# A change to a kernel

A Trainium2 kernel in Tile. Each change is traced through the code before it is run; then its result is given, and at the end why.

## The inputs

From the reference program:

~~~python
D_MODEL = 1024
BATCH = 1
SEQ = 256
DEPTH = 2
GRID_W = 64
CTX_LEN = 256
EPS = 1e-6
NEG_INF = -1e30
CHUNK = 128
SGU_GROUPS = 4
SGU_CH = 128
SGU_WIDTH = SGU_GROUPS * SGU_CH
HEAD_DIM = 64
N_Q_HEADS = 8
N_KV_HEADS = 2
Q_PER_KV = N_Q_HEADS // N_KV_HEADS
ATTN_WIDTH = N_Q_HEADS * HEAD_DIM
KV_WIDTH = N_KV_HEADS * HEAD_DIM
WINDOW = 128
ATTN_BLOCK = 128
ATTN_SCALE = HEAD_DIM ** -0.5
ROPE_BASE = 10000.0
ROPE_FREQS = HEAD_DIM // 4
EVEN_SPLITS = (SGU_WIDTH, 2 * SGU_WIDTH, 2 * SGU_WIDTH + ATTN_WIDTH, 2 * SGU_WIDTH + ATTN_WIDTH + KV_WIDTH)
IN_EVEN = 2 * SGU_WIDTH + ATTN_WIDTH + 2 * KV_WIDTH
MIX_EVEN = SGU_WIDTH + ATTN_WIDTH
D_RNN = 1280
LRU_BLOCKS = 10
LRU_BLOCK = D_RNN // LRU_BLOCKS
CONV_W = 4
CONV_LEFT = 2
LRU_C = 8.0
D_FF = 2816
N_EXPERTS = 8
TOP_K = 2
N_EVEN = (DEPTH + 1) // 2
N_ODD = DEPTH // 2
kernel_name = "hybrid_sgu_swa_rglru_moe_dit_block"
~~~

The reference program's inputs, by name, type and shape:

~~~text
x: float32 [1, 256, 1024]
c: float32 [1, 1024]
ctx: float32 [1, 256, 1024]
c_ctx: float32 [1024]
ada_w_e: float32 [1, 1024, 6144]
ada_b_e: float32 [1, 6144]
norm1_e: float32 [1, 1024]
norm2_e: float32 [1, 1024]
w_in_e: float32 [1, 1024, 1792]
sgu_w: float32 [1, 4, 128, 128]
sgu_b: float32 [1, 4, 128]
attn_sink: float32 [1, 8]
w_out_e: float32 [1, 1024, 1024]
ffn_w1: float32 [1, 1024, 2816]
ffn_w3: float32 [1, 1024, 2816]
ffn_w2: float32 [1, 2816, 1024]
ada_w_o: float32 [1, 1024, 6144]
ada_b_o: float32 [1, 6144]
norm1_o: float32 [1, 1024]
norm2_o: float32 [1, 1024]
w_in_o: float32 [1, 1024, 2560]
conv_w: float32 [1, 4, 1280]
conv_b: float32 [1, 1280]
lru_wa: float32 [1, 2, 10, 128, 128]
lru_ba: float32 [1, 2, 1280]
lru_wx: float32 [1, 2, 10, 128, 128]
lru_bx: float32 [1, 2, 1280]
lru_lambda: float32 [1, 2, 1280]
w_out_o: float32 [1, 1280, 1024]
router_w: float32 [1, 1024, 8]
moe_w1: float32 [1, 8, 1024, 2816]
moe_w3: float32 [1, 8, 1024, 2816]
moe_w2: float32 [1, 8, 2816, 1024]
final_norm: float32 [1024]
~~~

## The kernel

This version passes the check below. Parts that the changes do not touch are left out, as marked.

~~~python
import math
from contextlib import ExitStack
import numpy as np
import concourse.bass as bass
import concourse.tile as tile
from concourse import mybir
from concourse._compat import with_exitstack
from concourse.bass import ds
F32 = mybir.dt.float32
F32R = mybir.dt.float32r
I32 = mybir.dt.int32
U32 = mybir.dt.uint32
# ... lines 13 to 16 left out
P = 128
D = 1024
KT = D // P
NT = 4
# ... lines 21 to 23 left out
NB = 10
# ... lines 25 to 31 left out
C_ONE = C_LT + 128
C_SLOT = C_ONE + 128
C_E8 = C_SLOT + 128
C_TOT = C_E8 + 8
C_MASK = C_TOT
C_COS = C_MASK + 256
C_SIN = C_COS + 256
C_ID = C_SIN + 256
C_ALL = C_ID + 128
def shape_constants():
    c = np.zeros((P, C_ALL), np.float32)
    c[:, C_ID:C_ID + 128] = np.eye(P)
# ... lines 44 to 56 left out
    for p in range(P):
        dd = p % 64
        axis, half, f = dd // 32, (dd // 16) % 2, dd % 16
        ang = (pos[axis] * freqs[f]).astype(np.float32)
        c[p, C_COS:C_COS + 256] = np.cos(ang)
        c[p, C_SIN:C_SIN + 256] = np.sin(ang) * (1.0 if half else -1.0)
    c[:, C_SLOT:C_SLOT + 128] = i[None, :]
    c[:, C_E8:C_E8 + 8] = np.arange(8)
    return c
class Stream:
    def __init__(self, nc, units, slots, hslots, tag):
        self.nc, self.units, self.slots, self.hslots, self.tag = nc, units, slots, hslots, tag
        self.halves = [(i, j) for i, u in enumerate(units) if u["cut"] for j in range(2)]
# ... lines 70 to 77 stand in the diff
                return
            pool, tag = pool
            t = pool.tile([P, 2048], F32, tag=tag, name=f"raw{self.tag}{i}")
            for dst, src in self.units[i]["parts"](t):
                self.nc.sync.dma_start(dst, src)
            self.rt[i] = t
            self.n_dma += 1
    def pump(self):
        self.pump_dma()
        while self.n_split < len(self.halves):
            i, j = self.halves[self.n_split]
            pool, before = self.hslots(self.n_split)
            if i >= self.n_dma or pool is None or before is not None and before >= self.n_used:
                return
            h, l = [pool.tile([P, 1024], F32R, tag=k, name=f"{k}{self.tag}{i}{j}") for k in ("wh", "wl")]
            for hv, lv, src in self.units[i]["cut"](h, l, self.rt[i], j):
                sp = (self.nc.scalar.copy(hv, src),
                      self.nc.vector.tensor_tensor(lv, src, hv.bitcast(F32), op=ALU.subtract))
                if self.behind:
                    self.behind(*sp)
            self.hl[i, j] = (h, l)
            self.n_split += 1
            if j == 1:
                del self.rt[i]
                self.freed.add(i)
                self.pump_dma()
    def get(self, *keys, n=1, pump=True):
        self.n_used += self.cur
        self.cur = n
        if pump:
            self.pump()
        r = []
        for _ in range(n):
            i = self.n_get
            assert self.units[i]["key"] in keys, (self.units[i]["key"], keys)
            r.append(self.hl.pop((i, self.n_half)))
            self.n_half += 1
            if self.n_half == 2:
                self.n_half, self.n_get = 0, i + 1
        return r if n > 1 else r[0]
    def get_raw(self, key):
        i = self.n_get
        assert self.units[i]["key"] == key, (self.units[i]["key"], key)
# ... lines 121 to 124 left out
        return self.rt.pop(i)
    def done_raw(self):
        self.freed.add(self.n_get - 1)
# ... lines 128 to 130 left out
def by_columns(h, l, r, j):
    src = r.rearrange("p (k f) -> p k f", k=8)[:, :, 128 * j:128 * j + 128]
    return [tuple(t.rearrange("p (k f) -> p k f", k=8) for t in (h, l)) + (src,)]
def kunit(key, w, k0, nk, c0, ncol, cut=by_rows):
    def parts(t):
        dst = t[:, :nk * ncol].rearrange("p (k f) -> p k f", k=nk)
        src = w[k0 * P:(k0 + nk) * P, c0:c0 + ncol].rearrange("(k p) f -> p k f", p=P)
        return [(dst, src)]
# ... lines 139 to 141 left out
def views(hl, nk):
    return tuple(t.rearrange("p (k f) -> p k f", k=nk) for t in hl)
@with_exitstack
def tile_block(ctx, tc, a, out):
    nc = tc.nc
    V, S, T = nc.vector, nc.scalar, nc.tensor
    HALF_FF = D_FF // 256
    GW = [512] * 5 + [256]
    units = []
    we, wo = a["ada_w_e"][0], a["ada_w_o"][0]
    def ada_units(name, w, n):
        for u in range(2):
            units.append(kunit((name, n, u), w, 4 * u, 4, 512 * n, 512, None))
    def q_cut(h, l, r, j):
        src = r.rearrange("p (k a h d) -> p k a h d", k=4, a=2, h=4)[:, 2 * j:2 * j + 2]
        hv, lv = [t.rearrange("p (k h a d) -> p k h a d", k=2, h=4, a=2) for t in (h, l)]
        return [(hv[:, :, :, i], lv[:, :, :, i], src[:, :, i]) for i in range(2)]
    def woe_unit(u):
        w = a["w_out_e"][0]
        def parts(t):
            r = []
            for c in range(2):
                for i in range(2):
                    r0 = 512 + 256 * i + 64 * (2 * u + c)
                    r.append((t[64 * i:64 * i + 64, D * c:D * c + D], w[r0:r0 + 64, :]))
            return r
        return dict(key=("woe", 2 + u), parts=parts, cut=by_rows)
    def lru_unit(b):
        def parts(t):
            r = []
            for d in range(2):
                for j, w in enumerate((a["lru_wa"][0], a["lru_wx"][0])):
                    o = 256 * (2 * d + j)
                    r.append((t[:, o:o + 256].rearrange("p (h f) -> p h f", h=2),
                              w[d, 2 * b:2 * b + 2].rearrange("h p f -> p h f")))
            return r
        return dict(key=("lru", b), parts=parts, cut=None)
    def moe_p_units(e, g, w1, w3):
        r = []
        for nm, w in (("m1", w1), ("m3", w3)):
            if GW[g] == 512:
                r += [kunit((nm, e, g, u), w, 4 * u, 4, 512 * g, 512) for u in range(2)]
            else:
                r.append(kunit((nm, e, g, 0), w, 0, 8, 512 * g, 256))
        return r
    def moe_o_units(e, g, w2):
        return [kunit(("m2", e, g, u), w2, 4 * g + 2 * u, 2, 0, D) for u in range(GW[g] // 256)]
# ... lines 189 to 208 stand in the diff
            units += [cunit(("f1", g), f1, 256 * g), cunit(("f3", g), f3, 256 * g)]
            ada_units("ao", wo, AO[g])
        if g > 0:
            units.append(kunit(("f2", g - 1), f2, 2 * (g - 1), 2, 0, D))
    ada_units("ao", wo, AO[HALF_FF])
    ODD = [("gate", 0), ("gate", 1), ("rec", 0), ("gate", 2), ("lru", 0), ("rec", 1), ("rec", 2), ("lru", 1), ("gate", 3), ("rec", 3), ("lru", 2), ("rec", 4), ("lru", 3), ("gate", 4), ("lru", 4)]
    for k, b in ODD:
        units.append(lru_unit(b) if k == "lru" else cunit((k, b), wio, (D_RNN if k == "rec" else 0) + 256 * b))
    WHOLE = 3
    units += [kunit(("woo", b), a["w_out_o"][0], 2 * b, 2, 0, D, by_rows if b >= WHOLE else None)
              for b in range(NB // 2)]
    n_dense = len(units)
    steps = [(e, g) for e in range(NE) for g in range(6)]
    for k in range(len(steps) + 1):
        if k < len(steps):
            e, g = steps[k]
            units += moe_p_units(e, g, m1[e], m3[e])
        if k > 0:
            e, g = steps[k - 1]
            units += moe_o_units(e, g, m2[e])
# ... lines 229 to 231 left out
    cp = ctx.enter_context(tc.tile_pool(name="const", bufs=1))
    small = ctx.enter_context(tc.tile_pool(name="small", bufs=2))
    rawp = ctx.enter_context(tc.tile_pool(name="raw", bufs=NRAW))
    hlp = ctx.enter_context(tc.tile_pool(name="hl", bufs=HA))
    pp = ctx.enter_context(tc.tile_pool(name="ps", bufs=1, space=PSUM))
    ctr = [0]
    def nm(s):
        ctr[0] += 1
        return f"{s}_{ctr[0]}"
    def bank(tag, bufs):
        return pp.tile([P, 512], F32, tag=tag, bufs=bufs, name=nm(tag))
    def mm():
        return bank("mm", 4)
    def tr():
        return bank("tr", 2)
# ... lines 247 to 250 left out
    def mm3(dst, aH, aL, bH, bL, start, stop):
        T.matmul(dst, aH, bH, start=start, stop=False)
        T.matmul(dst, aH, bL, start=False, stop=False)
        return T.matmul(dst, aL, bH, start=False, stop=stop)
    rawB, hlB = [], []
    def slots(i):
# ... lines 257 to 260 left out
        before = i - NRAW_MOE if m >= NRAW_MOE else None
# ... lines 262 to 265 left out
        return (lp, "xn"), before
    h_dense = 2 * sum(u["cut"] is not None for u in units[:n_dense])
# ... lines 268 to 278 left out
    st = Stream(nc, units, slots, hslots, "")
    CT = cp.tile([P, C_TOT], F32, name="CT")
    ident = cp.tile([P, P], F32, name="ident")
    VT = cp.tile([P, 3, P], F32, name="VT")
    AB = cp.tile([P, 2, 2, 2, KT], F32, name="AB")
    Xl = cp.tile([P, 2, D], F32, name="Xl")
    gates = {}
    gates["ao", 5, 0] = cp.tile([P, D], F32, name="gate_o5")
    rwA = cp.tile([P, KT, NE], F32, name="rwA")
    lgB, cnt_p = [cp.tile([P, NE], F32, name=k) for k in ("lgB", "cntp")]
    G, M, M1, M2, pos, lg, mx, mf = [cp.tile([P, 2, NE], F32, name=k)
                                     for k in ("G", "M", "M1", "M2", "pos", "lg", "mxr", "mfr")]
# ... lines 291 to 296 stand in the diff
        return lp.tile(shape, dt, tag=tag, name=nm(tag))
    esA = ctx.enter_context(ExitStack())
    cpA = esA.enter_context(tc.tile_pool(name="constA", bufs=1))
    gates["ao", 2, 0] = cpA.tile([P, D], F32, name="gate_o2")
    rw = cpA.tile([P, KT, NE], F32, name="rw")
    esG = esA.enter_context(ExitStack())
    gpE = esG.enter_context(tc.tile_pool(name="gateE", bufs=1))
    Xc = gpE.tile([P, 2, D], F32, name="Xc")
    act = cpA.tile([P, KT, 32], F32, name="act")
    def xt(t):
        return Xl[:, t, :] if t < 2 else Xc[:, t - 2, :]
    def ada_mm(name, n):
        p = po()
        for u in range(2):
            w = st.get_raw((name, n, u)).rearrange("p (k f) -> p k f", k=4)
            for g in range(4):
                T.matmul(p[32 * g:32 * g + 32, :], act[:, 4 * u + g, :], w[:, g, :],
                         start=(u == 0), stop=(u == 1))
            st.done_raw()
        s = gpE.tile([P, 512], F32, tag="adas", bufs=2, name=nm("adas"))
        V.tensor_copy(s, p)
        return s
    def ada_fin(name, n, s, streams=(0, 1)):
        layer = 0 if name == "ae" else 1
        sec, half = n // 2, n % 2
        if sec in (2, 5):
            sl = slice(512 * half, 512 * half + 512)
            for s_ in streams:
                g = gates[name, sec, s_]
                p = tr()
                T.matmul(p, CT[:, C_SELB + 128 * s_:C_SELB + 128 * s_ + 128], s, start=True, stop=True)
                V.tensor_tensor(g[:, sl], p, g[:, sl], op=ALU.add)
            return
        p = tr()
        for j in range(4):
            T.matmul(p[:, 2 * j:2 * j + 2], s[:, 128 * j:128 * j + 128], CT[:, C_SEL2:C_SEL2 + 2],
                     start=True, stop=True)
        which, c0 = sec // 3, 4 * half
        bias = VT[:, layer, 8 * sec + c0:8 * sec + c0 + 4]
        pv = p[:, 0:8].rearrange("p (j s) -> p s j", s=2)
        for s_ in range(2):
            if sec % 3 == 0:
                V.tensor_tensor(AB[:, which, s_, 1, c0:c0 + 4], pv[:, s_], bias, op=ALU.add)
            else:
                t = small.tile([P, 4], F32, tag="adat", name=nm("adat"))
                V.tensor_tensor(t, pv[:, s_], bias, op=ALU.add)
                nrm = VT[:, layer, 48 + 8 * which + c0:48 + 8 * which + c0 + 4]
                V.scalar_tensor_tensor(AB[:, which, s_, 0, c0:c0 + 4], t, 1.0, nrm, op0=ALU.add, op1=ALU.mult)
    def gate_init(name, sec, streams, after):
        ab = a["ada_b_e" if name == "ae" else "ada_b_o"]
        for s_ in streams:
            if (name, sec, s_) not in gates:
                gates[name, sec, s_] = gpE.tile([P, D], F32, tag="gate", bufs=4, name=nm("gate"))
            g = gates[name, sec, s_]
            V.tensor_copy(g[:, 0:1], after)
            nc.scalar.dma_start(g, bcast_row(ab[0, sec * D:(sec + 1) * D], D))
    def rstd_of(ss, n, scale, tag):
        v, q, r, t = [small.tile([P, n], F32, tag=tag + c, name=nm(tag + c)) for c in "vqrt"]
        V.tensor_scalar(v, ss, scale, EPS, op0=ALU.mult, op1=ALU.add)
        root = S.activation(q, v, AF.Sqrt)
        V.reciprocal(r, q)
        V.tensor_tensor(t, v, r, op=ALU.mult)
        V.tensor_tensor(t, t, r, op=ALU.mult)
        V.tensor_scalar(t, t, -0.5, 1.5, op0=ALU.mult, op1=ALU.add)
        V.tensor_tensor(r, r, t, op=ALU.mult)
        rstd_of.root = root
        return r
    def stat(t, ss, junk):
        S.activation(junk, xt(t), AF.Square, accum_out=ss[:, t:t + 1])
    def new_ss():
        return small.tile([P, NT], F32, tag="ss", name=nm("ss"))
    def scale_rows(s_, ss, xn):
        r = rstd_of(ss[:, 2 * s_:2 * s_ + 2], 2, 1.0 / D, "nr")
        for i in range(2):
            V.tensor_scalar(xn[:, i, :], xt(2 * s_ + i), r[:, i:i + 1], None, op0=ALU.mult)
    def mod_T(xn, s_, which, c2, t):
        p = tr()
        for j in range(2):
            for i in range(2):
                c = 2 * c2 + j
                T.transpose(p[:, 256 * j + 128 * i:256 * j + 128 * i + 128], xn[:, i, c * P:c * P + P], ident)
        for j in range(2):
            c = 2 * c2 + j
            S.activation(t[:, j], p[:, 256 * j:256 * j + 256], AF.Identity,
# ... lines 381 to 386 stand in the diff
            for c2 in range(KT // 2):
                t = ht().rearrange("p (j f) -> p j f", j=2)
                mod_T(xn, s_, which, c2, t)
                cs = slice(256 * s_, 256 * s_ + 256)
                hs = hH[:, 2 * c2:2 * c2 + 2, cs]
                V.tensor_copy(hs, t)
                V.tensor_tensor(hL[:, 2 * c2:2 * c2 + 2, cs], t, hs.bitcast(F32), op=ALU.subtract)
    def h_tiles():
        return big("hH", [P, KT, 512], F32R), big("hL", [P, KT, 512], F32R)
    def ws_pair(key, hH, hL, evac, n=512, apart=False):
        def prod(w, p, ts):
            wH, wL = views(w, 8)
            for k in range(KT):
                mm3(p[:, ts], wH[:, k, :], wL[:, k, :], hH[:, k, ts], hL[:, k, ts], k == 0, k == KT - 1)
        if apart:
            w, p = st.get(key, n=2), [mm(), mm()]
            for s_ in range(2):
                for j in range(2):
                    prod(w[j], p[j], slice(256 * s_, 256 * s_ + 256))
# ... lines 406 to 408 left out
        for j in range(2):
            w, p = st.get(key), mm()
            prod(w, p, slice(0, n))
            evac(j, p)
    def resid(name, sec, t, half, p):
        sl = slice(512 * half, 512 * half + 512)
        tmp = cpA.tile([P, 512], F32, tag="rtmp", bufs=2, name=nm("rtmp"))
        V.tensor_tensor(tmp, p, gates[name, sec, t // 2][:, sl], op=ALU.mult)
        return V.tensor_tensor(xt(t)[:, sl], xt(t)[:, sl], tmp, op=ALU.add)
    def router():
        def ab_cols(k):
            return AB[:, 1, 0, k, :, None].to_broadcast([P, KT, NE])
        V.tensor_tensor(rwA, rw, ab_cols(0), op=ALU.mult)
        V.tensor_tensor(rw, rw, ab_cols(1), op=ALU.mult)
        p = po()
        for k in range(KT):
# ... lines 425 to 452 stand in the diff
            load_rows(50, 2, a["lru_ba"][0].rearrange("d (r f) -> (d r) f", f=P))
# ... lines 454 to 488 stand in the diff
            if pend:
# ... lines 490 to 495 stand in the diff
            sw = sp.tile([P, 4, P], F32, name="sw")
            nc.scalar.dma_start(sw, a["sgu_w"][0].rearrange("g p q -> p g q"))
            sb = sp.tile([P, 4, P], F32, name="sb")
            nc.scalar.dma_start(sb.rearrange("p g q -> p (g q)"), bcast_row(a["sgu_b"][0], 512))
            sk = sp.tile([P, 8], F32, name="sk")
# ... lines 501 to 535 stand in the diff
                    bs = small.tile([P, 6], F32, tag="bs", name=nm("bs"))
                    V.bn_stats(bs, vg[:, t, P * g:P * g + P])
                    V.bn_aggr(mv[:, 4 * t + g, :], bs)
            rs = rstd_of(mv[:, :, 1], 16, 1.0, "sg")
            for t in range(NT):
                for g in range(4):
                    j = 4 * t + g
                    V.tensor_scalar(vg[:, t, P * g:P * g + P], vg[:, t, P * g:P * g + P], mv[:, j, 0:1],
                                    rs[:, j:j + 1], op0=ALU.subtract, op1=ALU.mult)
            def rope(dst, p):
                sh = sp.tile([P, 256], F32, tag="rsh", bufs=2, name=nm("rsh"))
                V.stream_shuffle(sh, p[:, 0:256], SWAP16)
                V.tensor_tensor(dst[:, 0:256], p[:, 0:256], cos, op=ALU.mult)
                V.tensor_tensor(sh, sh, sin, op=ALU.mult)
                V.tensor_tensor(dst[:, 0:256], dst[:, 0:256], sh, op=ALU.add)
                S.copy(dst[:, 256:512], p[:, 256:512])
            kT = sp.tile([P, 512], F32, name="kT")
            vT = sp.tile([P, 512], F32, tag="pt", bufs=5, name="vT")
            def ev(j, p):
                if j == 0:
                    rope(kT, p)
# ... lines 557 to 563 stand in the diff
                wH, wL = views(st.get(("q", u // 2)), 2)
                for c in range(4):
                    cs = slice(P * c, P * c + P)
                    for k in range(2):
# ... lines 568 to 574 stand in the diff
                T.transpose(p[:, P * t:P * t + P], vT[:, P * t:P * t + P], ident)
            V.tensor_copy(vv, p.rearrange("p (t f) -> p t f", t=NT))
            swT = sp.tile([P, 4, P], F32, name="swT")
            p = tr()
            for g in range(4):
                T.transpose(p[:, P * g:P * g + P], sw[:, g, :], ident)
            S.copy(swT, p.rearrange("p (t f) -> p t f", t=4))
            for c in range(4):
                rope(qT[:, c], pq[c])
            xH, xL = hH, hL
            def sgu(g):
                p = po()
                for t in range(NT):
                    T.matmul(p[:, P * t:P * t + P], vg[:, t, P * g:P * g + P], swT[:, g, :], start=True, stop=True)
                m = ht().rearrange("p (t f) -> p t f", t=NT)
                V.tensor_tensor(m, p.rearrange("p (t f) -> p t f", t=NT),
                                sb[:, g, None, :].to_broadcast([P, NT, P]), op=ALU.add)
                mf = m.rearrange("p t f -> p (t f)")
                V.tensor_tensor(mf, mf, uT[:, g, :], op=ALU.mult)
                V.tensor_copy(xH[:, g, :], mf)
                V.tensor_tensor(xL[:, g, :], mf, xH[:, g, :].bitcast(F32), op=ALU.subtract)
            combos = [(c, i, t) for c in range(4) for i in range(2) for t in range(NT)]
            sc_t, pr_t, pt_t, ob = {}, {}, {}, {}
            def scores(j):
                c, i, t = combos[j]
                rw = slice(64 * i, 64 * i + 64)
                k0 = 0 if t < 2 else 256
                n = 512 - k0
                p = mm()
                T.matmul(p[:, :n], qT[rw, c, P * t:P * t + P], kT[rw, k0:512], start=True, stop=(t >= 2))
                if t < 2:
                    off = P - P * t
                    T.matmul(p[:, off:off + P], ident, CE[:, P * t:P * t + P],
                             start=False, stop=True)
                sc_t[j] = p
            def soft(j):
# ... lines 611 to 613 left out
                p = sc_t.pop(j)
                mx = small.tile([P, 4], F32, tag="mx", bufs=4, name=nm("mx"))
                V.tensor_reduce(mx[:, 0:1], p[:, :n], axis=AX.X, op=ALU.max)
                V.tensor_scalar(mx[:, 1:2], mx[:, 0:1], -0.125, nsk[:, h:h + 1], op0=ALU.mult, op1=ALU.min)
                pr = sp.tile([P, 512], F32, tag="pt", bufs=5, name=nm("pr"))
                S.activation(mx[:, 3:4], sk[:, h:h + 1], AF.Exp, bias=mx[:, 1:2], scale=1.0)
                S.activation(pr[:, :n], p[:, :n], AF.Exp, bias=mx[:, 1:2], scale=0.125, accum_out=mx[:, 2:3])
                V.tensor_tensor(mx[:, 2:3], mx[:, 2:3], mx[:, 3:4], op=ALU.add)
                V.reciprocal(mx[:, 2:3], mx[:, 2:3])
                V.tensor_scalar(pr[:, :n], pr[:, :n], mx[:, 2:3], None, op0=ALU.mult)
                pr_t[j] = pr
            def ptrans(j):
                nb = 4 if combos[j][2] < 2 else 2
                pr = pr_t.pop(j)
                p = tr()
                for b in range(nb):
                    T.transpose(p[:, P * b:P * b + P], pr[:, P * b:P * b + P], ident)
                pt = sp.tile([P, 512], F32, tag="pt", bufs=5, name=nm("pt"))
                S.copy(pt[:, :P * nb], p[:, :P * nb])
                pt_t[j] = pt
            def av(j):
                c, i, t = combos[j]
                pt = pt_t.pop(j)
# ... lines 637 to 640 left out
                for jj, b in enumerate(blocks):
                    T.matmul(ob[c][64 * i:64 * i + 64, P * t:P * t + P], vv[:, b, 64 * i:64 * i + 64],
                             pt[:, P * jj:P * jj + P], start=(jj == 0), stop=(jj == nb - 1))
                if i == 1 and t == NT - 1:
                    o = ob.pop(c)
                    S.copy(xH[:, 4 + c, :], o)
                    V.tensor_tensor(xL[:, 4 + c, :], o, xH[:, 4 + c, :].bitcast(F32), op=ALU.subtract)
# ... lines 648 to 659 left out
            order = [(t, h) for t in range(NT) for h in range(2)]
            def woe(k, t, h, w):
                tk, cs = slice(P * t, P * t + P), slice(512 * h, 512 * h + 512)
                mm3(accs[t, h], xH[:, k, tk], xL[:, k, tk], w[0][:, cs], w[1][:, cs], k == 0, k == KT - 1)
            for k in range(KT - 2):
                w = st.get(("woe", k // 2))
                for (t, h) in order:
                    if k == 0:
                        accs[t, h] = tr() if t == 0 else po() if t == 1 else mm()
                    woe(k, t, h, w)
            w = st.get(("woe", 3), n=2)
            ss = new_ss()
            for (t, h) in order:
                for k in range(2):
                    woe(KT - 2 + k, t, h, w[k])
                with tc.high_priority():
                    resid("ae", 2, t, h, accs[t, h])
                    if h == 1:
# ... lines 678 to 683 stand in the diff
            acc = sp.tile([P, NT, D], F32, name="facc")
            gs = {}
            def ffn_p(g):
                gH = sp.tile([P, 2, 512], F32R, tag="gH", bufs=2, name=nm("gH"))
                gL = sp.tile([P, 2, 512], F32R, tag="gL", bufs=2, name=nm("gL"))
                gs[g] = gH, gL
                s1 = {}
                def ev1(j, p):
                    s1[j] = sp.tile([P, 512], F32, tag="s1", bufs=3, name=nm("s1"))
                    S.activation(s1[j], p, AF.Silu)
                def ev3(j, p):
                    V.tensor_tensor(s1[j], s1[j], p, op=ALU.mult)
                    S.copy(gH[:, j, :], s1[j])
                    V.tensor_tensor(gL[:, j, :], s1[j], gH[:, j, :].bitcast(F32), op=ALU.subtract)
                ws_pair(("f1", g), hH, hL, ev1, apart=g == 0)
                ws_pair(("f3", g), hH, hL, ev3)
            def ffn_o(g):
                w = st.get(("f2", g), n=2)
                gH, gL = gs.pop(g)
                for t in range(NT):
                    for h in range(2):
                        tk, cs = slice(P * t, P * t + P), slice(512 * h, 512 * h + 512)
                        p = po()
                        for k in range(2):
                            mm3(p, gH[:, k, tk], gL[:, k, tk], w[k][0][:, cs], w[k][1][:, cs], k == 0, k == 1)
                        if g == 0:
                            S.copy(acc[:, t, cs], p)
                        else:
                            V.tensor_tensor(acc[:, t, cs], p, acc[:, t, cs], op=ALU.add)
            for g in range(HALF_FF):
                ffn_p(g)
                s_ = ada_mm("ao", AO[g])
                if 0 < g < HALF_FF - 1:
                    ffn_o(g - 1)
                ada_fin("ao", AO[g], s_, (0,))
                if AO[g] == 9:
                    router()
                if g == HALF_FF - 2:
                    for t in range(NT):
                        V.tensor_tensor(acc[:, t, :], acc[:, t, :], gates["ae", 5, t // 2], op=ALU.mult)
                        V.tensor_tensor(xt(t), xt(t), acc[:, t, :], op=ALU.add)
            ss = new_ss()
            w = st.get(("f2", HALF_FF - 2), ("f2", HALF_FF - 1), n=4)
            gl = [gs.pop(HALF_FF - 2), gs.pop(HALF_FF - 1)]
            for t in range(NT):
                for h in range(2):
                    tk, cs = slice(P * t, P * t + P), slice(512 * h, 512 * h + 512)
                    p = po()
                    for k in range(4):
                        gH, gL = gl[k // 2]
                        mm3(p, gH[:, k % 2, tk], gL[:, k % 2, tk], w[k][0][:, cs], w[k][1][:, cs], k == 0, k == 3)
                    with tc.high_priority():
                        resid("ae", 5, t, h, p)
                        if h == 1:
                            stat(t, ss, acc[:, t, :])
                if t % 2 == 1:
                    norm_s(0, t // 2, ss, acc[:, t - 1:t + 1, :], hH, hL)
            s_ = ada_mm("ao", AO[HALF_FF])
            ada_fin("ao", AO[HALF_FF], s_, (0,))
        esG.close()
        with tc.tile_pool(name="odd", bufs=1) as sp:
            gT = sp.tile([P, NB, 256], F32, name="gT")
            hs = sp.tile([P, NB, 256], F32, name="hs")
            def col(i):
                return VT[:, 2, i:i + 1]
            def gate(b):
                def ev_gate(j, p):
                    if b < 3:
                        S.activation(gT[:, 2 * b + j, :], p[:, :256], AF.Gelu_apprx_tanh)
                    else:
                        S.copy(gT[:, 2 * b + j, :], p[:, :256])
                ws_pair(("gate", b), hH, hL, ev_gate, n=256)
            tfs = {}
            def rec(b):
                def ev_rec(j, p):
                    blk = 2 * b + j
                    pv = p.rearrange("p (s f) -> p s f", s=2)
                    tf = sp.tile([P, 2, 256], F32, tag="tf", bufs=4, name=nm("tf"))
                    S.activation(tf, pv, AF.Identity, scale=col(20 + blk), bias=col(40 + blk))
                    for i, o in ((0, -2), (1, -1), (3, 1)):
                        lo, hi = max(0, -o), 256 - max(0, o)
                        V.scalar_tensor_tensor(tf[:, :, lo:hi], pv[:, :, lo + o:hi + o], col(10 * i + blk),
                                               tf[:, :, lo:hi], op0=ALU.mult, op1=ALU.add)
                    tfs[b, j] = tf.rearrange("p s f -> p (s f)")
                ws_pair(("rec", b), hH, hL, ev_rec)
# ... lines 769 to 772 left out
            def halves(k):
                return [sp.tile([P, 2, 512], F32, tag="rz", bufs=10, name=nm(k)) for _ in range(2)]
            def lru_gates(b):
                w = st.get_raw(("lru", b))[:, :1024].rearrange("p (d w h f) -> p d w h f", d=2, w=2, h=2)
                if b % 2 == 0:
                    t = big("xn", [P, 4, 512], F32)
# ... lines 779 to 782 left out
                for j in range(2):
                    for d in range(2):
                        for x in range(2):
                            p = (mm if j == 0 else tr if d == 0 else po)()
                            T.matmul(p, w[:, d, x, j, :], tfs[b, j], start=True, stop=True)
                            dst = (R, I)[x][j][:, d, :]
                            S.activation(dst, p, AF.Sigmoid, bias=col(50 + 20 * x + 10 * d + 2 * b + j))
                            if x == 1:
                                V.tensor_tensor(dst, dst, tfs[b, j], op=ALU.mult)
                st.done_raw()
                Z = halves("Z")
                for j in range(2):
                    for d in range(2):
                        last = S.activation(Z[j][:, d, :], R[j][:, d, :], AF.Tanh, scale=c20(sp8, b, j, d))
                parts[b] = R, I, Z
                return last
            def lru_decay(b):
                R, I, Z = parts[b]
                for j in range(2):
                    for d in range(2):
                        A_ = R[j][:, d, :]
                        last = S.activation(A_, A_, AF.Exp, scale=c20(nsp8, b, j, d))
                    for d in range(2):
                        sq = ht()
                        V.tensor_tensor(sq, R[j][:, d], R[j][:, d], op=ALU.mult)
                        V.scalar_tensor_tensor(Z[j][:, d], sq, 1.0, Z[j][:, d], op0=ALU.add, op1=ALU.mult)
# ... lines 809 to 837 left out
            for b in range(NB // 2):
# ... lines 839 to 856 left out
                if b < NB // 2 - 1:
                    for k in range(2):
                        wH, wL = st.get(("woo", b))
                        for t in range(2):
                            for h in range(2):
                                tk, cs = slice(P * t, P * t + P), slice(512 * h, 512 * h + 512)
# ... lines 863 to 868 left out
            for t in range(2):
                for h in range(2):
                    tk, cs = slice(P * t, P * t + P), slice(512 * h, 512 * h + 512)
# ... lines 872 to 874 left out
            with tc.issue_after(last_g.ins):
                S.activation(small.tile([P, 1], F32, tag="warm", name="warm"), CT[:, C_ONE:C_ONE + 1], AF.Sqrt)
            rr, sqs = {}, {}
            for t in range(2):
                sqs[t] = sq = small.tile([P, 2], F32, tag="sq", name=nm("sq"))
                for h in range(2):
                    cs, tk = slice(512 * h, 512 * h + 512), slice(P * t, P * t + P)
# ... lines 882 to 903 left out
        hlB.append(ctx.enter_context(tc.tile_pool(name="hlB", bufs=HB - HA)))
        moe = ctx.enter_context(tc.tile_pool(name="moe", bufs=1))
        rawB.append(ctx.enter_context(tc.tile_pool(name="rawB", bufs=NRAW_B)))
# ... lines 907 to 955 left out
        def gather(dst_key, dsp, n):
# ... lines 957 to 959 left out
            for c2 in range(KT // 2):
                p = tr() if dst_key or c2 < 2 else po()
                for j in range(2):
                    cs = slice(P * (2 * c2 + j), P * (2 * c2 + j) + P)
# ... lines 964 to 968 left out
                for j in range(2):
                    c = 2 * c2 + j
                    x = S.activation(tm[:, j], p[:, 256 * j:256 * j + n], AF.Identity,
                                     scale=AB[:, 1, 0, 0, c:c + 1], bias=AB[:, 1, 0, 1, c:c + 1])
# ... lines 973 to 987 left out
        def moe_p(s_, e, g, x, c0):
# ... lines 989 to 992 left out
            for name, p in (("m1", p1), ("m3", p3)):
                for u in range(8 // nk):
                    wH, wL = views(s_.get((name, e, g, u // 2)), nk)
# ... lines 996 to 1013 left out
        def moe_o(s_, e, g, key):
# ... lines 1015 to 1017 left out
            for k in range(GW[g] // P):
                wH, wL = s_.get(("m2", e, g, k // 2))
                js = slice(P * k, P * k + P)
                for h in range(2):
                    cs = slice(512 * h, 512 * h + 512)
# ... lines 1023 to 1065 left out
        st.behind = behind(last_h, last_l)
# ... lines 1067 to 1069 left out
        st.behind = behind(*done[1])
# ... lines 1071 to 1123 left out
    with ExitStack():
        fn = moe.tile([P, D], F32, tag="xTH", name="fn")
        nc.sync.dma_start(fn, bcast_row(a["final_norm"], D))
        for t in range(2):
# ... lines 1128 to 1132 left out
            for h in range(2):
                cs = slice(512 * h, 512 * h + 512)
# ... lines 1135 to 1155 left out
~~~

## The check

Each version is built for the chip and then run in the instruction-level simulator with its race detector on. The run must end, and the outputs must be finite and agree with the reference within bounds. A version can fail by a data race, a semaphore race, a deadlock, NaN or inf, wrong values, a read of memory that it has not written, or a refusal by the build. The simulator fills memory that was never written with NaN and refuses most reads of bytes that still belong to an earlier tile. Tile gives a tile its slot at its first write; tiles of one tag take their slots in the order in which the code first writes them, while other ready work may be reordered; a deadlock over slots is found when the kernel is built.

## Change 1, to the kernel above

~~~diff
--- before.py
+++ after.py
@@ -70,8 +70,8 @@
         self.n_dma = self.n_split = self.n_used = self.n_get = self.n_half = self.cur = 0
         self.rt, self.hl, self.freed = {}, {}, set()
         self.behind = None
-    def pump_dma(self):
-        while self.n_dma < len(self.units):
+    def pump_dma(self, n=None):
+        while self.n_dma < (n or len(self.units)):
             i = self.n_dma
             pool, before = self.slots(i)
             if pool is None or before is not None and before not in self.freed:
@@ -189,20 +189,21 @@
     win, wio = a["w_in_e"][0], a["w_in_o"][0]
     f1, f3, f2 = a["ffn_w1"][0], a["ffn_w3"][0], a["ffn_w2"][0]
     m1, m3, m2 = a["moe_w1"][0], a["moe_w3"][0], a["moe_w2"][0]
-    for n in range(4):
-        ada_units("ae", we, n)
     e1_units = [kunit(("v", u), win, 4 * u, 4, 512, 512) for u in range(2)]
     e1_units += [cunit(("u", u), win, 256 * u) for u in range(2)]
     e1_units.append(cunit("kv", win, 1536))
     e1_units += [kunit(("q", u), win, 4 * u, 4, 1024, 512, q_cut) for u in range(2)]
     e1_units.append(kunit(("woe", 0), a["w_out_e"][0], 0, 2, 0, D))
+    for n in (0, 2):
+        ada_units("ae", we, n)
     for i, un in enumerate(e1_units):
         units.append(un)
-        if i < 7:
-            ada_units("ae", we, 4 + i)
+        for n in ((1, 3), (4,), (5,), (6,), (7,), (8,), (9,), ())[i]:
+            ada_units("ae", we, n)
     units.append(kunit(("woe", 1), a["w_out_e"][0], 2, 2, 0, D))
     units += [woe_unit(u) for u in range(2)]
-    ada_units("ae", we, 11)
+    for n in (10, 11):
+        ada_units("ae", we, n)
     AO = list(range(12))
     for g in range(HALF_FF + 1):
         if g < HALF_FF:
@@ -291,6 +292,7 @@
     mi = cp.tile([P, 2, NE], U32, name="mir")
     ovf = cp.tile([P, 3, 2, 3], F32, name="ovf")
     ovi = cp.tile([P, 8], I32, name="ovi")
+    sp8, nsp8 = [cp.tile([P, 20], F32, name=f"lam{i}") for i in range(2)]
     e8 = CT[:, C_E8:C_E8 + 8]
     lp = ctx.enter_context(tc.tile_pool(name="long", bufs=1))
     def big(tag, shape, dt):
@@ -381,6 +383,28 @@
                          scale=AB[:, which, s_, 0, c:c + 1], bias=AB[:, which, s_, 1, c:c + 1])
     def ht():
         return lp.tile([P, 512], F32, tag="ht", bufs=2, name=nm("ht"))
+    def turn_rows(s_, ss, xn):
+        scale_rows(s_, ss, xn)
+        for c2 in range(KT // 2):
+            p = mm()
+            for j in range(2):
+                for i in range(2):
+                    c = 2 * c2 + j
+                    T.transpose(p[:, 256 * j + 128 * i:256 * j + 128 * i + 128], xn[:, i, c * P:c * P + P], ident)
+            for j in range(2):
+                c = 2 * c2 + j
+                S.copy(xn[:, :, c * P:c * P + P], p[:, 256 * j:256 * j + 256].rearrange("p (i f) -> p i f", i=2))
+    def mod_turned(which, s_, c2, xn, hH, hL):
+        t = ht().rearrange("p (j i f) -> p j i f", j=2, i=2)
+        for j in range(2):
+            c = 2 * c2 + j
+            S.activation(t[:, j], xn[:, :, c * P:c * P + P], AF.Identity,
+                         scale=AB[:, which, s_, 0, c:c + 1], bias=AB[:, which, s_, 1, c:c + 1])
+        cs = slice(256 * s_, 256 * s_ + 256)
+        t = t.rearrange("p j i f -> p j (i f)")
+        hs = hH[:, 2 * c2:2 * c2 + 2, cs]
+        V.tensor_copy(hs, t)
+        V.tensor_tensor(hL[:, 2 * c2:2 * c2 + 2, cs], t, hs.bitcast(F32), op=ALU.subtract)
     def norm_s(which, s_, ss, xn, hH, hL):
         with tc.high_priority():
             scale_rows(s_, ss, xn)
@@ -425,28 +449,35 @@
             T.matmul(p[:, :NE], CT[:, C_ONE:C_ONE + 128], rw[:, k, :], start=(k == 0), stop=(k == KT - 1))
         V.tensor_copy(lgB, p[:, :NE])
     with ExitStack():
-        with tc.tile_pool(name="rows", bufs=1) as sp:
-            nc.scalar.dma_start(ident, a["shape_consts"][:, C_ID:C_ALL])
-            crow = sp.tile([16, P], F32, name="crow")
-            nc.scalar.dma_start(crow[0:8, :], a["c"][0].rearrange("(r f) -> r f", f=P))
-            nc.scalar.dma_start(crow[8:16, :], a["c_ctx"].rearrange("(r f) -> r f", f=P))
-            st.pump_dma()
-            for s_, k in enumerate(("x", "ctx")):
-                for i in range(2):
-                    nc.sync.dma_start(xt(2 * s_ + i), a[k][0, P * i:P * i + P, :])
-            nc.scalar.dma_start(CT, a["shape_consts"][:, 0:C_TOT])
-            p = tr()
-            T.transpose(p[:, 0:16], crow, ident[0:16, 0:16])
-            V.memset(act, 0.0)
-            S.activation(act[:, :, 0:2], p[:, 0:16].rearrange("p (s k) -> p k s", s=2), AF.Silu)
-            rows = sp.tile([P, 3, P], F32, name="rows")
-            V.memset(rows, 0.0)
-            def load_rows(r0, l, src):
-                nc.scalar.dma_start(rows[r0:r0 + src.shape[0], l, :], src)
-            for l, (b, n1, n2) in enumerate((("ada_b_e", "norm1_e", "norm2_e"), ("ada_b_o", "norm1_o", "norm2_o"))):
-                load_rows(0, l, a[b][0].rearrange("(r f) -> r f", f=P))
-                load_rows(48, l, a[n1][0].rearrange("(r f) -> r f", f=P))
-                load_rows(56, l, a[n2][0].rearrange("(r f) -> r f", f=P))
+        rows = cpA.tile([P, 3, P], F32, name="rows")
+        crow = ht()[0:16, 0:P]
+        nc.scalar.dma_start(ident, a["shape_consts"][:, C_ID:C_ALL])
+        nc.scalar.dma_start(crow[0:8, :], a["c"][0].rearrange("(r f) -> r f", f=P))
+        nc.scalar.dma_start(crow[8:16, :], a["c_ctx"].rearrange("(r f) -> r f", f=P))
+        st.pump_dma(2)
+        for i in range(2):
+            nc.sync.dma_start(xt(i), a["x"][0, P * i:P * i + P, :])
+        st.pump_dma()
+        for i in range(2):
+            nc.sync.dma_start(xt(2 + i), a["ctx"][0, P * i:P * i + P, :])
+        V.memset(rows, 0.0)
+        def load_rows(r0, l, src):
+            nc.scalar.dma_start(rows[r0:r0 + src.shape[0], l, :], src)
+        def load_mod(l, b, n1, n2):
+            load_rows(0, l, a[b][0].rearrange("(r f) -> r f", f=P))
+            load_rows(48, l, a[n1][0].rearrange("(r f) -> r f", f=P))
+            load_rows(56, l, a[n2][0].rearrange("(r f) -> r f", f=P))
+        load_mod(0, "ada_b_e", "norm1_e", "norm2_e")
+        nc.scalar.dma_start(CT, a["shape_consts"][:, 0:C_TOT])
+        p = tr()
+        T.transpose(p[:, 0:16], crow, ident[0:16, 0:16])
+        V.memset(act, 0.0)
+        S.activation(act[:, :, 0:2], p[:, 0:16].rearrange("p (s k) -> p k s", s=2), AF.Silu)
+        p = tr()
+        T.transpose(p[:, 0:P], rows[:, 0, :], ident)
+        V.tensor_copy(VT[:, 0], p[:, 0:P])
+        def late_rows():
+            load_mod(1, "ada_b_o", "norm1_o", "norm2_o")
             nc.scalar.dma_start(rw, a["router_w"][0].rearrange("(k p) e -> p k e", p=P))
             load_rows(0, 2, a["conv_w"][0].rearrange("j (r f) -> (j r) f", f=P))
             load_rows(40, 2, a["conv_b"][0].rearrange("(r f) -> r f", f=P))
@@ -454,35 +485,27 @@
             load_rows(70, 2, a["lru_bx"][0].rearrange("d (r f) -> (d r) f", f=P))
             load_rows(90, 2, a["lru_lambda"][0].rearrange("d (r f) -> (d r) f", f=P))
             p = tr()
-            for l in range(3):
+            for l in range(1, 3):
                 T.transpose(p[:, P * l:P * l + P], rows[:, l, :], ident)
-            V.tensor_copy(VT, p[:, :3 * P].rearrange("p (l f) -> p l f", l=3))
-        lam = VT[:, 2, 90:110]
-        sp8, nsp8 = [cp.tile([P, 20], F32, name=f"lam{i}") for i in range(2)]
-        e_, s_, q_ = [small.tile([P, 20], F32, tag=f"lamt{i}", bufs=1, name=f"lamt{i}") for i in range(3)]
-        V.tensor_scalar(e_, lam, -1.0, None, op0=ALU.mult)
-        V.tensor_tensor(e_, e_, lam, op=ALU.min)
-        S.activation(e_, e_, AF.Exp)
-        V.tensor_scalar(s_, e_, 2.0, None, op0=ALU.add)
-        V.reciprocal(s_, s_)
-        V.tensor_tensor(s_, s_, e_, op=ALU.mult)
-        V.tensor_tensor(q_, s_, s_, op=ALU.mult)
-        V.tensor_scalar(sp8, q_, 1.0 / 17, 1.0 / 15, op0=ALU.mult, op1=ALU.add)
-        for i in (13, 11, 9, 7, 5, 3, 1):
-            V.tensor_tensor(sp8, sp8, q_, op=ALU.mult)
-            V.tensor_scalar(sp8, sp8, 1.0 / i, None, op0=ALU.add)
-        V.tensor_tensor(sp8, sp8, s_, op=ALU.mult)
-        V.tensor_scalar(e_, lam, -1.0, 0.0, op0=ALU.mult, op1=ALU.max)
-        V.scalar_tensor_tensor(sp8, sp8, 2.0, e_, op0=ALU.mult, op1=ALU.add)
-        V.tensor_scalar(sp8, sp8, 8.0, None, op0=ALU.mult)
-        V.tensor_scalar(nsp8, sp8, -1.0, None, op0=ALU.mult)
-        pend = None
-        for n in range(4):
-            s = ada_mm("ae", n)
-            if pend:
-                ada_fin(*pend)
-            pend = ("ae", n, s)
-        ada_fin(*pend)
+            V.tensor_copy(VT[:, 1:], p[:, P:3 * P].rearrange("p (l f) -> p l f", l=2))
+            lam = VT[:, 2, 90:110]
+            e_, s_, q_ = [small.tile([P, 20], F32, tag=f"lamt{i}", bufs=1, name=f"lamt{i}") for i in range(3)]
+            V.tensor_scalar(e_, lam, -1.0, None, op0=ALU.mult)
+            V.tensor_tensor(e_, e_, lam, op=ALU.min)
+            S.activation(e_, e_, AF.Exp)
+            V.tensor_scalar(s_, e_, 2.0, None, op0=ALU.add)
+            V.reciprocal(s_, s_)
+            V.tensor_tensor(s_, s_, e_, op=ALU.mult)
+            V.tensor_tensor(q_, s_, s_, op=ALU.mult)
+            V.tensor_scalar(sp8, q_, 1.0 / 17, 1.0 / 15, op0=ALU.mult, op1=ALU.add)
+            for i in (13, 11, 9, 7, 5, 3, 1):
+                V.tensor_tensor(sp8, sp8, q_, op=ALU.mult)
+                V.tensor_scalar(sp8, sp8, 1.0 / i, None, op0=ALU.add)
+            V.tensor_tensor(sp8, sp8, s_, op=ALU.mult)
+            V.tensor_scalar(e_, lam, -1.0, 0.0, op0=ALU.mult, op1=ALU.max)
+            V.scalar_tensor_tensor(sp8, sp8, 2.0, e_, op0=ALU.mult, op1=ALU.add)
+            V.tensor_scalar(sp8, sp8, 8.0, None, op0=ALU.mult)
+            V.tensor_scalar(nsp8, sp8, -1.0, None, op0=ALU.mult)
         pend = []
         def ada_step(n):
             s = ada_mm("ae", n)
@@ -490,6 +513,32 @@
                 ada_fin(*pend.pop())
             pend.append(("ae", n, s))
         with tc.tile_pool(name="e1", bufs=1) as sp:
+            vg = sp.tile([P, NT, 512], F32, name="vg")
+            uT = sp.tile([P, 4, 512], F32, name="uT")
+            xns = [t.rearrange("p a f -> p (a f)").rearrange("p (i f) -> p i f", i=2) for t in (vg, uT)]
+            ss = new_ss()
+            for t in range(NT):
+                stat(t, ss, xns[t // 2][:, t % 2, :])
+            for s_ in range(2):
+                turn_rows(s_, ss, xns[s_])
+            late_rows()
+            hH, hL = h_tiles()
+            pv = [mm() for _ in range(NT)]
+            for u in range(4):
+                if u % 2 == 0:
+                    for n in (u // 2, 2 + u // 2):
+                        ada_step(n)
+                    ada_fin(*pend.pop())
+                    for c2 in range(u, u + 2):
+                        for s_ in range(2):
+                            mod_turned(0, s_, c2, xns[s_], hH, hL)
+                wH, wL = views(st.get(("v", u // 2)), 2)
+                for t in range(NT):
+                    tk = slice(P * t, P * t + P)
+                    for k in range(2):
+                        mm3(pv[t], hH[:, 2 * u + k, tk], hL[:, 2 * u + k, tk], wH[:, k, :], wL[:, k, :],
+                            u == 0 and k == 0, u == 3 and k == 1)
+            ada_step(4)
             CE = sp.tile([P, C_ID - C_TOT], F32, name="CE")
             nc.scalar.dma_start(CE, a["shape_consts"][:, C_TOT:C_ID])
             cos, sin = CE[:, C_COS - C_TOT:C_COS - C_TOT + 256], CE[:, C_SIN - C_TOT:C_SIN - C_TOT + 256]
@@ -501,35 +550,16 @@
             nc.scalar.dma_start(sk, bcast_row(a["attn_sink"][0], 8))
             nsk = sp.tile([P, 8], F32, name="nsk")
             V.tensor_scalar(nsk, sk, -1.0, None, op0=ALU.mult)
-            vg = sp.tile([P, NT, 512], F32, name="vg")
-            uT = sp.tile([P, 4, 512], F32, name="uT")
-            xns = [t.rearrange("p a f -> p (a f)").rearrange("p (i f) -> p i f", i=2) for t in (vg, uT)]
-            ss = new_ss()
-            for t in range(NT):
-                stat(t, ss, xns[t // 2][:, t % 2, :])
-            hH, hL = h_tiles()
-            for s_ in range(2):
-                norm_s(0, s_, ss, xns[s_], hH, hL)
             for sec in (2, 5):
                 gate_init("ae", sec, (0, 1), hH[:, 0, 0:1].bitcast(F32))
                 gate_init("ao", sec, (0,), hH[:, 0, 0:1].bitcast(F32))
-            pv = [mm() for _ in range(NT)]
-            for u in range(4):
-                wH, wL = views(st.get(("v", u // 2)), 2)
-                for t in range(NT):
-                    tk = slice(P * t, P * t + P)
-                    for k in range(2):
-                        mm3(pv[t], hH[:, 2 * u + k, tk], hL[:, 2 * u + k, tk], wH[:, k, :], wL[:, k, :],
-                            u == 0 and k == 0, u == 3 and k == 1)
-                if u % 2 == 1:
-                    ada_step(4 + u // 2)
             for t in range(NT):
                 S.activation(vg[:, t, :], pv[t], AF.Gelu_apprx_tanh)
             for u in range(2):
                 def ev(j, p, u=u):
                     S.activation(uT[:, 2 * u + j, :], p, AF.Gelu_apprx_tanh)
                 ws_pair(("u", u), hH, hL, ev)
-                ada_step(6 + u)
+                ada_step(5 + u)
             mv = sp.tile([P, 16, 2], F32, name="mv")
             for t in range(NT):
                 for g in range(4):
@@ -557,7 +587,7 @@
                 else:
                     S.copy(vT, p)
             ws_pair("kv", hH, hL, ev)
-            ada_step(8)
+            ada_step(7)
             qT = big("xn", [P, 4, 512], F32)
             pq = [mm() for _ in range(4)]
             for u in range(4):
@@ -568,7 +598,7 @@
                         mm3(pq[c], wH[:, k, cs], wL[:, k, cs], hH[:, 2 * u + k, :], hL[:, 2 * u + k, :],
                             u == 0 and k == 0, u == 3 and k == 1)
                 if u % 2 == 1:
-                    ada_step(9 + u // 2)
+                    ada_step(8 + u // 2)
             vv = sp.tile([P, NT, P], F32, name="vv")
             p = tr()
             for t in range(NT):
@@ -678,6 +708,7 @@
                         stat(t, ss, xns[t // 2][:, t % 2, :])
                 if h == 1 and t % 2 == 1:
                     norm_s(1, t // 2, ss, xns[t // 2], hH, hL)
+            ada_step(10)
             ada_step(11)
             ada_fin(*pend.pop())
         with tc.tile_pool(name="ffn", bufs=1) as sp:
~~~

### Trace

1. Diff, in order.
 - `pump_dma(n=None)`: an optional bound on the raw-weight DMA loop (raw pool).
 - Unit list: ada units reordered to 0,2 | v0 | 1,3 | v1 | 4 | u0 | 5 | u1 | 6 | kv | 7 | q0 | 8 | q1 | 9 | woe0 | woe1, woe2, woe3 | 10, 11.
 - `sp8, nsp8` allocated earlier, in `cp`.
 - New `turn_rows` and `mod_turned`: tags `mm` and `ht`, tiles `xns`, `AB`, `hH`, `hL`.
 - Preamble: `rows` moves to `cpA`, `crow` becomes an `ht` slice, `VT[:, 0]` is filled first, and `late_rows` fills `VT[:, 1:]`.
 - The first four ada sections leave the preamble.
 - e1 start: stats, turning, `late_rows`, and the v loop with `ada_step` 0,2 then 1,3, then `ada_step(4)`.
 - Each later `ada_step` number falls by one: 5,6 after u; 7 after kv; 8,9 in q.
 - `ada_step(10)` is added after the woe loop, before `ada_step(11)`.

2. Stream order. Does a `get` meet the wrong key? The consumer takes ae0, ae2, then halves of v0 (u=0,1), ae1, ae3, v1 (u=2,3), ae4, u0, ae5, u1, ae6, kv, ae7, q0, ae8, q1, ae9, woe0, woe1, woe2, woe3 (n=2), ae10, ae11. The tuple `((1, 3), (4,), (5,), (6,), (7,), (8,), (9,), ())[i]` has eight entries for eight `e1_units`. The orders agree on every trip.

3. First DMAs. `st.pump_dma(2)` issues units 0 and 1 (ae0's two halves), then x rows, then `st.pump_dma()` continues from `n_dma` = 2, then ctx rows. With n=None, `(n or len(self.units))` is the old bound. The x and ctx destinations `xt(0..3)` are tiles that no stream unit touches. Nothing is dropped.

4. `crow = ht()[0:16, 0:P]`: two DMAs write rows 0:8 and 8:16, all 16x128 entries, before the transpose with `ident[0:16, 0:16]`, itself loaded above. Two `ht` slots exist, and the next `ht()` is in `mod_turned`; Tile's release waits for the transpose. Closed.

5. `VT`. `V.memset(rows, 0.0)` precedes the row DMAs, so all of `rows[:, 0, :]` is defined. `load_mod(0, ...)` fills 0:48, 48:56 and 56:64, the transpose follows, and `VT[:, 0]` is copied. Only layer 0 is read by the "ae" `ada_fin` calls. `late_rows` writes layers 1 and 2 before `lam` is read. `sp8` is fully written by `V.tensor_scalar(sp8, q_, ...)` before use. `rows` in `cpA` costs 3*128*4 = 1536 bytes more per partition after the preamble; the total cannot be formed from the printed lines.

6. `turn_rows`. `scale_rows` writes both 1024-column rows of `xn`. For c2=0, c=0,1: four transposes fill columns 0:128, 128:256, 256:384, 384:512 of one 2 KiB `mm` bank; `S.copy` writes `xn[:, :, 0:128]` and `[:, :, 128:256]` as [128, 2, 128]. For c2=3 the blocks are 768:896 and 896:1024. Each block is read before being overwritten, through the bank. ScalarE reads fp32 PSUM, which is legal. The `mm` tiles are done before the four `pv` tiles are held; during the v loop, ada uses `po` and `tr` instead. No slot cycle appears.

7. `mod_turned` at u=0: c2=0,1 reads AB columns 0:4 of which=0, shift index 1 and scale index 0. `ada_step(0)` leaves [0]; `ada_step(2)` finishes 0 and leaves [2]; `ada_fin(*pend.pop())` finishes 2. n=0 is sec 0 half 0, n=2 is sec 1 half 0: exactly columns 0:4. At u=2 sections 1 and 3 supply columns 4:8. `hH`/`hL` chunks 0..3 exist for u=0,1 and 4..7 for u=2,3. Shapes agree: `t` becomes [128, 2, 256], as does `hs`.

8. `vg` is overwritten by the Gelu after the v loop, while `xns[0]` was last read by `mod_turned` at u=2. Tile orders write after read. Likewise `uT`.

9. Gates. `ada_step(4)` finds `pend` empty, so it only stores 4. `gate_init` then creates the gates, and `ada_step(5)` finishes 4 into `gates["ae", 2, s_]`. This order is right, though it sets `pend` going one section behind.

10. Run `pend` on. `ada_step(5)` finishes 4; 6 finishes 5; 7 finishes 6; 8 finishes 7; 9, at q's u=3, finishes 8 and leaves `pend` = [("ae", 9, s)]. Before the change, `ada_step(10)` at this same place finished 9. Now the next printed `ada_step` is `ada_step(10)`, after the woe loop.

11. Who needs section 9 before then? n=9 gives sec = 4, half = 1; sec%3 = 1, which = 1, c0 = 4, so `ada_fin` writes `AB[:, 1, s_, 0, 4:8]` for both streams. Inside the woe loop stands `norm_s(1, t // 2, ss, xns[t // 2], hH, hL)`, run at t=1 and t=3. It calls `mod_T(xn, s_, which, c2, t)` for c2 = 0..3, whose activation has `scale=AB[:, which, s_, 0, c:c + 1]`. At c2=0 columns 0,1 come from n=8: written. At c2=2 column 4 and at c2=3 columns 6,7 come from n=9: not yet written.

12. Could another write reach those bytes? `AB` is allocated once in `cp` and no printed line fills it whole; `ada_fin` is the only printed writer. The "ao" sections with which=1 come later. Lines 648 to 659 are left out; an extra `ada_fin(*pend.pop())` there would close this, but no printed line shows one. Tile cannot reorder the later write before the earlier read: it takes the pair as write after read.

13. Effect. `AB` lies in the constant pool from the start, so these bytes belong to no earlier tile and hold the simulator's NaN fill. The activation scales columns 4..7 by NaN; `hH` and `hL` get NaN, and the ffn matmuls sum over all eight chunks, so every ffn product is NaN and reaches the residual rows. The Trainium skill's ScalarE page states `out = func(scale * in + bias)`, so a NaN scale is not masked.

14. Remaining place: `ada_step(10)`, `ada_step(11)` and the last pop finish 9, 10 and 11; the sec 5 gates are read only in ffn, so they are in time.

15. Weighing: the stream order, turning and row moves hold. The one fault is the section 9 scale, read in the woe loop before its delayed `ada_fin`, on every schedule. It is a never-written read whose bytes are NaN fill, so the expected first sign is NaN; a report naming the unwritten read itself is the alternative. The remaining doubt is the omitted lines.

Verdict before the run: it produces NaN or inf (chance of passing: 17 in 100).

### Result

The version read memory that it had not written, or went out of bounds.

~~~text
RuntimeError: Attempt to read data for sbuf tensor AB_73 (id: 9) accessed memory that's uninitialized
~~~

## Trying a fix

Step 11 found this: `AB_73` is the `AB` tile, and its columns 4 to 7 of `AB[:, 1, s_, 0]`, section 9's scale, are the unwritten ones; the message prints no columns. Section 9 must be finished before `norm_s(1, ...)`; directly after the q loop, `pend` holds only it.

~~~diff
--- before.py
+++ after.py
@@ -600,4 +600,5 @@
                 if u % 2 == 1:
                     ada_step(8 + u // 2)
+            ada_fin(*pend.pop())
             vv = sp.tile([P, NT, P], F32, name="vv")
             p = tr()
~~~

The pop finishes section 9 before the woe loop. `ada_step(10)` then finds `pend` empty, `ada_step(11)` finishes 10 and the last pop finishes 11, both before ffn reads the sec 5 gates. The stream order stays. The pop takes one `tr` bank, written and read within `ada_fin`, while `pq` holds the `mm` banks, so no slot cycle is expected. The remaining risk is a later fault that the first one hid. Chance of passing: 90 in 100.

The patched version passed the check.

The run confirms that finishing section 9 right after the q loop removes the refused read and that no second fault lies behind it in the simulator; the patched version was not run on a chip. It cures the fault and keeps the whole change. It gives up only section 9's one-call delay in `pend`. Untested, the pop could also stand just before `xH, xL = hH, hL`.

## Why change 1 failed

The deciding rule, refusal of a read of bytes never written, comes from the check. It applies because each `ada_step(n)` finishes only the section pushed before it, so a section's columns are written one call late. Before the change the last call of the q loop was `ada_step(10)`, which finished section 9 ahead of the woe loop; renumbering made it `ada_step(9)`. By the code a chip would scale with leftover SBUF bytes and give wrong rows (not run).

The trace in hindsight. The cause was right, but the first sign was not. Steps 10 and 11 decided it.

Step 15 is false in "the expected first sign is NaN": the simulator refused the read itself, which that step gave only as the alternative. Step 13's NaN reaching the residual rows was therefore never seen.

Step 12 left lines 648 to 659 open; the message, with the repair that passes, settles that nothing there wrote the columns in time.

To carry over. When a change renumbers calls that each finish the previous call's work, list which item is still pending at every reader, and check that the reader's columns were finished before it; the simulator refuses most reads of a never-written column, such as the read of an activation's scale here.
